# A change to a kernel

A Trainium2 kernel in Tile. Each change is traced through the code before it is run; then its result is given, and at the end why.

## The inputs

From the reference program:

~~~python
D_MODEL = 1024
BATCH = 1
SEQ = 2048
DEPTH = 1
SSM_WIDTH = D_MODEL // 2
SSM_GROUP = 16
SSM_GROUPS = SSM_WIDTH // SSM_GROUP
SSM_STATE = 64
N_HEADS = 8
HEAD_DIM = 64
ATTN_WIDTH = N_HEADS * HEAD_DIM
KV_DIM = HEAD_DIM
IDX_HEADS = 4
IDX_DIM = 64
INDEX_TOPK = 256
Q_BLOCK = 128
N_BRANCH = 2
D_FF = -(-8 * D_MODEL // (3 * 256)) * 256
RMS_EPS = 1e-6
DT_MIN = 1e-3
DT_MAX = 1e-1
IN_SIZES = (SSM_WIDTH, ATTN_WIDTH, KV_DIM, KV_DIM, IDX_HEADS * IDX_DIM, IDX_DIM, IDX_HEADS, N_BRANCH * D_MODEL)
IN_COLS = sum(IN_SIZES)
IN_SPLITS = tuple(int(s) for s in np.cumsum(IN_SIZES)[:-1])
kernel_name = "hybrid_s5_dsa_gated_block"
_drawn_inputs = setup_inputs
def setup_inputs(seed: int = 0) -> dict:
    key = jax.random.key(seed)
    ks = jax.random.split(key, 24)
    f32 = jnp.float32
    nrm = lambda k, shape, s: jax.random.normal(k, shape, f32) * s
    gain = lambda k, shape: 1.0 + 0.02 * jax.random.normal(k, shape, f32)
    Ld = DEPTH
    G, N, P = SSM_GROUPS, SSM_STATE, SSM_GROUP
    a_im = jnp.broadcast_to(math.pi * jnp.arange(N, dtype=f32), (Ld, G, N)) + 0.01 * jax.random.normal(ks[4], (Ld, G, N), f32)
    log_dt = jax.random.uniform(ks[5], (Ld, G), f32, math.log(DT_MIN), math.log(DT_MAX))
    return {
        "x": jax.random.normal(ks[0], (BATCH, SEQ, D_MODEL), f32),
        "norm1_g": gain(ks[1], (Ld, D_MODEL)),
        "w_in": nrm(ks[2], (Ld, D_MODEL, IN_COLS), D_MODEL ** -0.5),
        "A_re": -0.5 + 0.01 * jax.random.normal(ks[3], (Ld, G, N), f32),
        "A_im": a_im,
        "log_dt": log_dt,
        "B_re": nrm(ks[6], (Ld, G, N, P), (2 * P) ** -0.5),
        "B_im": nrm(ks[7], (Ld, G, N, P), (2 * P) ** -0.5),
        "C_re": nrm(ks[8], (Ld, G, P, N), (2 * N) ** -0.5),
        "C_im": nrm(ks[9], (Ld, G, P, N), (2 * N) ** -0.5),
        "D_skip": nrm(ks[10], (Ld, SSM_WIDTH), 1.0),
        "w_glu": nrm(ks[11], (Ld, SSM_WIDTH, SSM_WIDTH), SSM_WIDTH ** -0.5),
        "b_glu": nrm(ks[12], (Ld, SSM_WIDTH), 0.01),
        "q_norm_g": gain(ks[13], (Ld, HEAD_DIM)),
        "k_norm_g": gain(ks[14], (Ld, KV_DIM)),
        "idx_k_norm_g": gain(ks[15], (Ld, IDX_DIM)),
        "w_proj_ssm": nrm(ks[16], (Ld, SSM_WIDTH, D_MODEL), SSM_WIDTH ** -0.5),
        "w_proj_attn": nrm(ks[17], (Ld, ATTN_WIDTH, D_MODEL), ATTN_WIDTH ** -0.5),
        "w_out": nrm(ks[18], (Ld, D_MODEL, D_MODEL), D_MODEL ** -0.5),
        "norm2_g": gain(ks[19], (Ld, D_MODEL)),
        "w_ffn_gate": nrm(ks[20], (Ld, D_MODEL, D_FF), D_MODEL ** -0.5),
        "w_ffn_up": nrm(ks[21], (Ld, D_MODEL, D_FF), D_MODEL ** -0.5),
        "w_ffn_down": nrm(ks[22], (Ld, D_FF, D_MODEL), D_FF ** -0.5),
    }
def setup_inputs(seed=0):
    import zlib
    import numpy as np
    out = dict(_drawn_inputs(seed))
    spreads = {}
    factors = {'norm1_g': 4.854,
     'A_re': 64.0,
     'A_im': 31.952,
     'log_dt': 32.912,
     'B_re': 44.808,
     'B_im': 44.84,
     'C_re': 44.632,
     'C_im': 45.208,
     'b_glu': 46.258,
     'q_norm_g': 8.0,
     'k_norm_g': 8.0,
     'idx_k_norm_g': 8.0,
     'norm2_g': 3.918}
    for name, (base, spread) in spreads.items():
        noise = np.random.default_rng([zlib.crc32(name.encode()), seed]).standard_normal(out[name].shape)
        drawn = base * np.exp(spread * noise) if base else spread * noise
        out[name] = __import__('jax').numpy.asarray(drawn.astype(out[name].dtype))
    for name, factor in factors.items():
        out[name] = (out[name] * factor).astype(out[name].dtype)
    return out
~~~

## The kernel

This version passes the check below. Parts that the changes do not touch are left out, as marked.

~~~python
import math
from collections import deque
from contextlib import ExitStack
import numpy as np
import concourse.bacc as bacc
import concourse.bass as bass
import concourse.tile as tile
from concourse import bass_utils, mybir
from concourse.masks import make_identity
F32 = mybir.dt.float32
F32R = mybir.dt.float32r
BF16 = mybir.dt.bfloat16
# ... lines 13 to 17 left out
PSUM = bass.MemoryType.PSUM
DRAM = bass.MemoryType.DRAM
L = 2048
D = 1024
KD = D // 128
NT = L // 128
HALF = L // 2
# ... lines 25 to 27 left out
IH = 4
# ... lines 29 to 31 left out
G = 32
NST = 64
PG = 16
SW = G * PG
TC = 8
NCH = L // TC
# ... lines 38 to 44 left out
class Pace:
# ... lines 46 to 100 left out
        after = [self.done.get(self.key(z)) for z in aps if z is not out]
        after = [d for d in after if d and (d[1] != eng or eng in ("SP", "DVE", "POOL"))]
# ... lines 103 to 127 left out
    def at(self, eng, *what):
        return lambda: self.when(eng, what) + (None,)
# ... lines 130 to 132 left out
    def idle(self, eng, *what, on=None):
        return lambda: self.when(eng, what) + (on or eng,)
# ... lines 135 to 164 left out
        self.__dict__.update(pace=pace, name=name, eng=eng)
# ... lines 166 to 178 left out
class Pool:
    def __init__(self, pace, pool, bufs):
        self.pace, self.pool, self.bufs, self.last = pace, pool, bufs, {}
    def tile(self, shape, dt, name, tag=None, bufs=None):
        n = bufs or self.bufs
        t = self.pool.tile(shape, dt, name=name, **({} if tag is None else {"tag": tag}),
                           **({} if bufs is None else {"bufs": bufs}))
        q = self.last.setdefault(tag or name, deque())
        if len(q) == n:
            d = self.pace.used.get(q.popleft())
            if d:
                self.pace.used[t.tensor.name] = d
        q.append(t.tensor.name)
        return t
    def free_at(self, tag, bufs=None):
        def time():
            q = self.last.get(tag, ())
            return self.pace.unused(q[0]) if len(q) == (bufs or self.bufs) else 0.0
        return time
class Loader:
    def __init__(self, b, pool, bufs, items):
        self.b, self.pool, self.bufs, self.todo = b, pool, bufs, deque(items)
        self.here, self.count, self.allowed = deque(), 0, 0
        self.fill()
    def fill(self):
        while self.todo and len(self.here) < self.bufs:
            shape, src, dest = self.todo.popleft()
            raw = self.pool.tile(shape, F32, name="raw")
            self.b.nc.sync.dma_start(raw, src)
            self.here.append((raw, dest))
    def split(self):
        raw, dest = self.here.popleft()
# ... lines 211 to 220 left out
        p.spare(lo).tensor_tensor(lo, raw, hi.bitcast(F32), op=ALU.subtract)
# ... lines 222 to 231 left out
class Rings(Loader):
    def __init__(self, b, pool, bufs, items):
        self.pools, self.made, self.gone, self.tiles = {}, {}, {}, {}
        super().__init__(b, pool, bufs, items)
    def ring(self, kind, pool, size, per=1):
# ... lines 237 to 241 left out
    def fill(self):
        while self.todo:
            kind, parts, copy, kept = self.todo[0]
# ... lines 245 to 254 left out
            raw = self.pool.tile([128, 1024], F32, name="raw")
# ... lines 256 to 265 left out
        for copy, w in self.stores:
            self.b.nc.sync.dma_start(copy, w.bitcast(F32))
    def place(self, kind):
        pool, size, per = self.pools[kind]
        q = self.made[kind] % per
        if q == 0:
            self.tiles[kind].append(pool.tile([128, 2, per, 1024], F32R, name="w" + kind))
# ... lines 273 to 277 left out
        pool, size, per = self.pools[kind]
# ... lines 279 to 282 left out
        per = self.pools[kind][2]
# ... lines 284 to 291 left out
class Block:
    def __init__(self, ctx, tc, a, out):
        self.tc, self.a, self.out = tc, a, out
        self.pace = self.nc = nc = Pace(tc.nc)
# ... lines 296 to 304 left out
        self.zeros = c.tile([128, 1], F32, name="zeros")
# ... lines 306 to 309 left out
        self.wi = c.tile([128, NT, IH], F32, name="wi")
# ... lines 311 to 322 left out
    def pool(self, st, name, bufs, space=None, side="left"):
        kw = {} if space is None else {"space": space}
        return Pool(self.pace, st.enter_context(self.tc.tile_pool(name=name, bufs=bufs, side=side,
                                                                 reuse_waits="tile", **kw)), bufs)
# ... lines 327 to 330 left out
        mm(ps, ah, bh, start=start, stop=False)
        mm(ps, ah, bl, start=False, stop=False)
        mm(ps, al, bh, start=False, stop=stop)
# ... lines 334 to 351 left out
    def norm_factor(self, x, sm, jk=None):
# ... lines 353 to 355 left out
        ss = sm.tile([128, 1], F32, name="ss")
# ... lines 357 to 360 left out
    def transpose_tile(self, h, hi, lo, psp, name="tp"):
# ... lines 362 to 370 left out
    def phase1(self, hT, params, after):
        nc, a, at = self.nc, self.a, self.pace.at
        NEVER = ("PE", 1e9, None)
        with ExitStack() as st, ExitStack() as early:
            wp = self.pool(st, "w1", 2, side="right")
            sm = self.pool(st, "sm1", 2, side="right")
            gp = self.pool(st, "gk1", 1, side="right")
# ... lines 378 to 417 left out
            def weights(c0, n):
                w = wp.tile([128, 2, KD, 512], F32R, name="w")
                self.pace.parts[w.tensor.name] = lambda o: o // 512
                def step(k):
                    if not raws:
                        load(k)
                    raw = raws.popleft()
                    lo = nc.vector if not products[0] and k % 2 == 1 else nc.gpsimd
                    self.split(raw[:, :n], w[:, 0, k, :n], w[:, 1, k, :n], nc.vector, lo)
                def load(k, raw=None):
                    raws.append(raw_p.tile([128, 512], F32, name="raw") if raw is None else raw)
# ... lines 429 to 442 left out
            def gemm(w, n, t0, step=1):
# ... lines 444 to 446 left out
                sl = slice(t0, t0 + 128 if step == 1 else HALF, step)
# ... lines 448 to 573 left out
    def kv_post(self, kv, t0, gkk, sm, ps_t):
        nc, at = self.nc, self.pace.at
        N = 2
# ... lines 577 to 579 left out
        ss = sm.tile([128, N, 2], F32, name="kss", bufs=1)
# ... lines 581 to 584 left out
        nc.vector.tensor_reduce(ss, jk, axis=AX.X, op=ALU.add)
# ... lines 586 to 621 left out
    def gates(self, hT, st):
# ... lines 623 to 626 left out
        tiles = []
        def item(ct, b):
            k0, c0 = b * KD // 2, CG + ct * 128
            def dest():
                if b == 0:
                    tiles.append(wp.tile([128, 2, KD, 128], F32R, name="gw"))
# ... lines 633 to 640 left out
        psp = self.pool(st, "gps", 2, PSUM)
# ... lines 642 to 653 left out
        for q, (n, tg) in enumerate(order):
# ... lines 655 to 659 left out
            sl = slice(tg * 512, (tg + 1) * 512)
# ... lines 661 to 676 left out
    def topk(self, st, groups, KL):
        nc, at, idle = self.nc, self.pace.at, self.pace.idle
        sp = self.pool(st, "ts", 1, side="right")
        qp = self.pool(st, "tq", 2, side="right")
        banks = ExitStack()
        psp = self.pool(banks, "tps", 2, PSUM, side="right")
# ... lines 683 to 711 left out
        S = {}
        states = []
        for j, (tiles, wide) in enumerate(groups):
            for i in tiles:
                S[i] = sp.tile([128, (i + 1) * 128], F32, name=f"S{i}")
# ... lines 717 to 799 left out
        for j, (tiles, b) in enumerate(states):
# ... lines 801 to 806 left out
            ss = qp.tile([128, n], F32, name="ssum")
# ... lines 808 to 822 left out
            def sign():
# ... lines 824 to 856 left out
    def attention(self, st, tiles, nP, nT, causal):
        nc, at = self.nc, self.pace.at
# ... lines 859 to 861 left out
        ip = self.pool(st, "ai", 2, side="right")
# ... lines 863 to 883 left out
        def scores(i, hp, q, bias, kk, s):
            W = (i + 1) * 128
            res = []
            for h2 in range(2):
# ... lines 888 to 892 left out
                for c in range(0, W, 512):
                    n = min(512, W - c)
                    yield self.pace.idle("PE", q, bias, kk, ps_l.free_at("lg"), on="DVE")
# ... lines 896 to 900 left out
                    nc.vector.tensor_tensor_reduce(out=P[:, c:c + n], in0=ps[:, :n], in1=bias[:, c:c + n],
                                                   scale=self.rq[:, i, h:h + 1], op0=ALU.add, op1=ALU.min,
# ... lines 903 to 905 left out
                for b in range(0, W, 1024):
                    e = min(W, b + 1024)
                    yield at("ACT", m)
                    nc.scalar.activation(P[:, b:e], P[:, b:e], AF.Exp, bias=m[:, j:j + 1], scale=-1.0,
                                         accum_out=s[:, b // 1024, h:h + 1])
                res.append(P)
            cur[0] = res
        def values(i, hp, res, ya, s, v):
# ... lines 914 to 921 left out
            for k0 in range(0, nk, 2):
                kn = min(2, nk - k0)
                yield at("PE", *res, ps_t.free_at("pt"), tp.free_at("th"), tp.free_at("tl"))
# ... lines 925 to 931 left out
                nc.scalar.copy(th[:, :kn], pt[:, :kn])
                nc.vector.tensor_tensor(tl[:, :kn], pt[:, :kn], th[:, :kn].bitcast(F32), op=ALU.subtract)
# ... lines 934 to 936 left out
                queue.append((th, tl, k0, kn))
# ... lines 938 to 942 left out
            nc.scalar.copy(t, po[64:128])
            for h2 in range(2):
                sl = slice(h2 * 128, (h2 + 1) * 128)
                nc.vector.tensor_tensor(ya[h2 * 64:(h2 + 1) * 64, hp], po[0:64, sl], t[:, sl], op=ALU.add)
        def finish(i, ya, s, hsel):
            if (i + 1) * 128 > 1024:
                nc.vector.tensor_tensor(s[:, 0], s[:, 0], s[:, 1], op=ALU.add)
            yield at("PE", s, ps_l.free_at("lg"))
# ... lines 951 to 956 left out
            yield at("PE", r2, ps_l.free_at("lg"))
# ... lines 958 to 967 left out
            for z, y in enumerate((yh, yl)):
# ... lines 969 to 979 left out
        nc.vector.tensor_tensor(hf, hf, self.ident[:NH, :NH].rearrange("p (a b) -> p a b", b=2)[:, :, :, None]
                                .to_broadcast([NH, NH // 2, 2, 64]), op=ALU.add)
# ... lines 982 to 984 left out
        def score_stream():
            for i in tiles:
                q, bias = qs.popleft(), biases.popleft()
                if i < tiles[-1]:
                    qs.append(load_q(i + 1))
                    if nb > 1:
                        biases.append(load_bias(i + 1))
                ya = sm.tile([128, 4, 128], F32, name="ya")
                s = sm.tile([128, 2, NH], F32, name="s")
                for hp in range(NH // 2):
                    yield from scores(i, hp, q, bias, kk, s)
                    ready.append((i, hp, cur[0], ya, s))
                if i < tiles[-1] and nb == 1:
                    biases.append(load_bias(i + 1))
        def value_stream():
            fin = None
            while True:
                yield lambda: at("PE") if ready else NEVER
                p = ready.popleft()
# ... lines 1004 to 1014 left out
    def exp_parts(self, dv, x, pool, shape, tag):
        ts, stt, tt = dv.tensor_scalar, dv.scalar_tensor_tensor, dv.tensor_tensor
        k, r, p, e, em = (pool.tile(shape, F32, name=f"{tag}{n}") for n in "krpef")
        pw = pool.tile(shape, I32, name=f"{tag}w")
# ... lines 1019 to 1021 left out
        ts(k, k, MAGIC, None, op0=ALU.subtract)
# ... lines 1023 to 1030 left out
        two = pw.bitcast(F32)
        tt(p, p, two, op=ALU.mult)
        tt(e, p, two, op=ALU.add)
        stt(em, two, -1.0, p, op0=ALU.add, op1=ALU.add)
        return e, em
    def sincos(self, dv, x, pool, shape):
        ts, stt, tt = dv.tensor_scalar, dv.scalar_tensor_tensor, dv.tensor_tensor
        k, r, q, s, v = (pool.tile(shape, F32, name=f"sc{n}") for n in "krqsv")
        MAGIC = 12582912.0
        ts(k, x, 0.5 / math.pi, MAGIC, op0=ALU.mult, op1=ALU.add)
        ts(k, k, MAGIC, None, op0=ALU.subtract)
        c1 = 6.28125
        c2 = float(np.float32(round((2 * math.pi - c1) * 2 ** 17) / 2 ** 17))
        c3 = 2 * math.pi - c1 - c2
        stt(r, k, -c1, x, op0=ALU.mult, op1=ALU.add)
        stt(r, k, -c2, r, op0=ALU.mult, op1=ALU.add)
        stt(r, k, -c3, r, op0=ALU.mult, op1=ALU.add)
        ts(r, r, 0.125, None, op0=ALU.mult)
        tt(q, r, r, op=ALU.mult)
        ts(s, q, 1.0 / 362880.0, None, op0=ALU.mult)
        for c in (-1.0 / 5040.0, 1.0 / 120.0, -1.0 / 6.0):
            stt(s, s, c, q, op0=ALU.add, op1=ALU.mult)
        stt(s, s, 1.0, r, op0=ALU.add, op1=ALU.mult)
        ts(v, q, -1.0 / 40320.0, None, op0=ALU.mult)
        for c in (1.0 / 720.0, -1.0 / 24.0, 0.5):
            stt(v, v, c, q, op0=ALU.add, op1=ALU.mult)
        for _ in range(3):
            ts(q, v, -2.0, 2.0, op0=ALU.mult, op1=ALU.add)
            tt(v, s, s, op=ALU.mult)
# ... lines 1060 to 1074 stand in the diff
        dv, sync, cmul = Later(queue, nc.vector), Later(queue, nc.sync), self.cmul
        sh = [128, NS]
        A = {}
        for n in ("A_re", "A_im"):
            A[n] = wk.tile(sh, F32, name=n)
            ap = a[n]
            sync.dma_start(A[n], bass.AP(tensor=ap.tensor, offset=ap.offset, ap=[[1, 128], [128, NS]]))
        dt = wk.tile(sh, F32, name="dt")
        ap = a["log_dt"]
        for g2 in range(2):
            sync.dma_start(dt[g2 * 64:(g2 + 1) * 64],
                              bass.AP(tensor=ap.tensor, offset=ap.offset + g2, ap=[[0, 64], [2, NS]]))
        Ds = pr.tile([32, NS], F32, name="Ds")
        ap = a["D_skip"]
        sync.dma_start(Ds, bass.AP(tensor=ap.tensor, offset=ap.offset, ap=[[1, 32], [32, NS]]))
        B, C, turns = [], [], []
        for n in ("B_re", "B_im"):
            t = wk.tile([128, NS, PG], F32, name=n)
            ap = a[n]
            sync.dma_start(t, bass.AP(tensor=ap.tensor, offset=ap.offset,
                                         ap=[[PG, 128], [128 * PG, NS], [1, PG]]))
            B.append(t)
        for n in ("C_re", "C_im"):
            t = pr.tile([128, NS, PG], F32, name=n)
            ap = a[n]
            for b in range(2):
                raw = wk.tile([128, 2, NST], F32, name=f"{n}{b}")
                for sp in range(8):
# ... lines 1103 to 1112 stand in the diff
        edt, _ = self.exp_parts(dv, dt, wk, sh, "ed")
        dv.tensor_copy(dt, edt)
        x = wk.tile(sh, F32, name="xx")
        dv.tensor_tensor(x, ar, dt, op=ALU.mult)
        mag, em = self.exp_parts(dv, x, wk, sh, "em")
        th = wk.tile(sh, F32, name="th")
        dv.tensor_tensor(th, ai, dt, op=ALU.mult)
        sn, vc = self.sincos(dv, th, wk, sh)
        cs, abr, abi, nr, den, t1, t2, cor, coi = (wk.tile(sh, F32, name=f"p{n}") for n in
                                                  ("cs", "abr", "abi", "nr", "den", "t1", "t2", "cor", "coi"))
        m8 = pr.tile(sh, F32, name="m8")
        dv.tensor_scalar(cs, vc, -1.0, 1.0, op0=ALU.mult, op1=ALU.add)
        dv.tensor_tensor(abr, mag, cs, op=ALU.mult)
        dv.tensor_tensor(abi, mag, sn, op=ALU.mult)
        dv.tensor_tensor(t1, mag, vc, op=ALU.mult)
        dv.tensor_tensor(nr, em, t1, op=ALU.subtract)
        dv.tensor_tensor(t1, ar, ar, op=ALU.mult)
        dv.tensor_tensor(t2, ai, ai, op=ALU.mult)
        dv.tensor_tensor(den, t1, t2, op=ALU.add)
        dv.reciprocal(den, den)
        dv.tensor_tensor(t1, nr, ar, op=ALU.mult)
        dv.tensor_tensor(t2, abi, ai, op=ALU.mult)
        dv.tensor_tensor(t1, t1, t2, op=ALU.add)
        dv.tensor_tensor(cor, t1, den, op=ALU.mult)
        dv.tensor_tensor(t1, abi, ar, op=ALU.mult)
        dv.tensor_tensor(t2, nr, ai, op=ALU.mult)
        dv.tensor_tensor(t1, t1, t2, op=ALU.subtract)
        dv.tensor_tensor(coi, t1, den, op=ALU.mult)
# ... lines 1141 to 1143 left out
        ap_r, ap_i = (pr.tile([128, NS, TC + 1], F32, name=f"pw{n}") for n in "ri")
        ph_r, ph_i = (wk.tile([128, NS, TC + 1], F32, name=f"ph{n}") for n in "ri")
        s1, s2 = (wk.tile([128, NS, 4], F32, name=f"pws{n}") for n in "12")
        for re, im, b_r, b_i in ((ap_r, ap_i, abr, abi), (ph_r, ph_i, cs, sn)):
# ... lines 1148 to 1151 left out
            for n in (1, 2, 4):
                br = re[:, :, n:n + 1].to_broadcast([128, NS, n])
                bi = im[:, :, n:n + 1].to_broadcast([128, NS, n])
                cmul(dv, re[:, :, n + 1:2 * n + 1], im[:, :, n + 1:2 * n + 1], re[:, :, 1:n + 1], im[:, :, 1:n + 1],
                     br, bi, s1[:, :, :n], s2[:, :, :n])
        NW = NCH.bit_length() - 1
        wt = [pr.tile([128, NS, NW], F32, name=f"wt{n}") for n in "ri"]
        for z, w in zip((ph_r, ph_i), wt):
            dv.tensor_copy(w[:, :, 0:1], z[:, :, TC:TC + 1])
        for j in range(NW - 1):
            re, im = (w[:, :, j:j + 1] for w in wt)
            cmul(dv, wt[0][:, :, j + 1:j + 2], wt[1][:, :, j + 1:j + 2], re, im, re, im, s1[:, :, :1], s2[:, :, :1])
        Bb = [pr.tile([128, NS, PG], F32, name=f"Bb{i}") for i in range(2)]
        u1, u2 = (wk.tile([128, NS, PG], F32, name=f"u{n}") for n in "12")
        cr = cor[:, :, None].to_broadcast([128, NS, PG])
        ci = coi[:, :, None].to_broadcast([128, NS, PG])
        cmul(dv, Bb[0], Bb[1], B[0], B[1], cr, ci, u1, u2)
        eye = pr.tile([32, PG], F32, name="eye")
        dv.tensor_tensor(eye, self.ident[:32, 0:PG], self.ident[:32, PG:2 * PG], op=ALU.add)
        queue.extend(turns)
        return m8, ap_r, ap_i, wt, Bb, C, eye, Ds
    def ssm(self, st, params):
        nc, at, cmul = self.nc, self.pace.at, self.cmul
        NBLK, SB = 8, 2
        GB = 2 * SB
        gp, dv = nc.gpsimd, nc.vector
        m8, ap_r, ap_i, wt, Bb, C, eye, Ds = params
        NW = wt[0].shape[2]
        wk = self.pool(st, "swk", 1)
        psp = self.pool(st, "sps", 1, PSUM)
# ... lines 1182 to 1188 stand in the diff
                ss = slice(s0, s0 + SB)
                Gr, Gi = (wk.tile([128, SB, TC + 1, PG], F32, name=f"G{n}", bufs=2) for n in "ri")
# ... lines 1191 to 1232 stand in the diff
                    for g2 in range(2):
                        nc.sync.dma_start(Mv[ta * PG:(ta + 1) * PG, :, g2, ta * PG:],
                                          K0[g2 * PG:(g2 + 1) * PG].rearrange("p s t c -> p s (t c)")
                                          [:, :, :128 - ta * PG])
                ET = wk.tile([128, 2, SB, 128], F32, name="ET", bufs=2)
                for i, E in enumerate((Er, Ei)):
                    yield at("PE", E, psp.free_at("sp"), wk.free_at("ET", 2) if i == 0 else 0.0)
                    ps = psp.tile([128, 512], F32, name="sp")
                    for sp in range(SB):
                        nc.tensor.transpose(ps[:, sp * 128:(sp + 1) * 128],
                                            E[:, sp].rearrange("p t c -> p (t c)"), self.ident)
                    nc.scalar.copy(ET[:, i].rearrange("p s n -> p (s n)"), ps[:, :SB * 128])
# ... lines 1245 to 1257 stand in the diff
            U = wk.tile([128, 2, GB, 128], F32, name="U")
            for ct in range(2):
                nc.sync.dma_start(U[:, ct], self.u_d[ct][:, blk * GB:(blk + 1) * GB].rearrange("c g t p -> c g (t p)"))
            return U
        def solve(blk):
            s0 = blk * SB
            U = Us.popleft()
            yield lambda: at("PE") if made else NEVER
            Gr, Gi, M, ET, pc = made.popleft()
            Ut = wk.tile([128, GB, 2, 128], F32, name="Ut")
            for g in range(0, GB, 2):
                yield at("PE", U, psp.free_at("sp"))
                ps = psp.tile([128, 512], F32, name="sp")
                for q in range(4):
                    nc.tensor.transpose(ps[:, q * 128:(q + 1) * 128], U[:, q % 2, g + q // 2], self.ident)
                nc.scalar.copy(Ut[:, g:g + 2].rearrange("p g a c -> p (g a c)"), ps)
            if blk + 1 < NBLK:
                Us.append(load(blk + 1))
            ee = wk.tile([128, 2, SB, NCH], F32, name="ee")
            e = [ee[:, i] for i in range(2)]
            for sp in range(SB):
                yield at("PE", ET, Ut, psp.free_at("sp"))
                ps = psp.tile([128, 512], F32, name="sp")
                for i in range(2):
                    for g2 in range(2):
                        nc.tensor.matmul(ps[g2 * 64:(g2 + 1) * 64, i * 256:(i + 1) * 256],
                                         ET[:, i, sp, g2 * 64:(g2 + 1) * 64],
                                         Ut[:, sp * 2 + g2].rearrange("p a c -> p (a c)"), start=True, stop=True)
                for i in range(2):
                    nc.scalar.copy(e[i][:, sp], ps[:, i * 256:(i + 1) * 256])
            sct = wk.tile([128, 2, SB, NCH], F32, name="sct")
            sc = [sct[:, i] for i in range(2)]
            yield at("DVE", pc[0], pc[1], ee)
            dv.tensor_tensor(sc[0], e[0], pc[0], op=ALU.mult)
            dv.tensor_tensor(sc[1], e[1], pc[1], op=ALU.mult)
            dv.tensor_tensor(sc[0], sc[0], sc[1], op=ALU.add)
            yield at("DVE")
            dv.tensor_tensor(e[1], e[1], pc[0], op=ALU.mult)
            dv.tensor_tensor(e[0], e[0], pc[1], op=ALU.mult)
            dv.tensor_tensor(e[1], e[1], e[0], op=ALU.subtract)
            yield at("DVE")
            for sp in range(SB):
                dm = m8[:, s0 + sp:s0 + sp + 1].to_broadcast([128, NCH])
                dv.tensor_tensor_scan(e[0][:, sp], dm, sc[0][:, sp], 0.0, op0=ALU.mult, op1=ALU.add)
                dv.tensor_tensor_scan(sc[1][:, sp], dm, e[1][:, sp], 0.0, op0=ALU.mult, op1=ALU.add)
                yield at("DVE")
            yield lambda: at("DVE") if closed[0] == blk else NEVER
            S = wk.tile([128, 2, SB, NCH], F32, name="S")
            Sr, Si = S[:, 0], S[:, 1]
            c1 = slice(0, NCH - 1)
            gp.memset(Sr[:, :, 0:1], 0.0)
            gp.memset(Si[:, :, 0:1], 0.0)
            x1, x2 = sc[0][:, :, c1], e[1][:, :, c1]
            dv.tensor_tensor(x1, e[0][:, :, c1], pc[0][:, :, c1], op=ALU.mult)
            dv.tensor_tensor(x2, sc[1][:, :, c1], pc[1][:, :, c1], op=ALU.mult)
            dv.tensor_tensor(Sr[:, :, 1:], x1, x2, op=ALU.subtract)
            yield at("DVE")
            dv.tensor_tensor(x1, e[0][:, :, c1], pc[1][:, :, c1], op=ALU.mult)
# ... lines 1316 to 1342 stand in the diff
            states.append(Y)
        def gelu(blk, Y):
            y = Y.rearrange("p t a g c -> p t (a g c)")
            z = wk.tile([128, TC, 2 * GB * PG], F32, name="z", tag="S")
            yield at("ACT", Y)
            nc.scalar.activation(z, y, AF.Square, scale=math.sqrt(0.044715))
            yield at("DVE", z)
            dv.scalar_tensor_tensor(z, z, 1.0, y, op0=ALU.add, op1=ALU.mult)
            yield at("ACT", z)
            nc.scalar.activation(z, z, AF.Tanh, scale=math.sqrt(2.0 / math.pi))
            yield at("DVE", z)
            dv.scalar_tensor_tensor(z, z, 1.0, y, op0=ALU.add, op1=ALU.mult)
            yT = wk.tile([128, HALF], F32, name="yT", tag="Y")
            yv = yT.rearrange("p (c t) -> p t c", t=TC)
            for b in range(2):
                yield at("PE", z, psp.free_at("sp"))
                ps = psp.tile([128, 512], F32, name="sp")
                for q in range(4):
                    nc.tensor.transpose(ps[:, q * 128:(q + 1) * 128], z[:, b * 4 + q], self.ident)
                nc.scalar.activation(yv[:, b * 4:(b + 1) * 4], ps.rearrange("p (t c) -> p t c", t=4), AF.Copy, scale=0.5)
            closed[0] += 1
            yield at("SP", yT)
            for ct in range(2):
                nc.sync.dma_start(self.y_d[blk][ct], yT[ct * 64:(ct + 1) * 64])
        states, closed = [], [0]
        Us = deque([load(0)])
        def apply():
            last = []
            for blk in range(NBLK):
                yield from self.pace.among(last + [solve(blk)])
                last = [gelu(blk, states.pop())]
            yield from last[0]
        return self.pace.among([apply(), prepare()])
    def glu(self):
        nc, a, at = self.nc, self.a, self.pace.at
        n = 256
        with ExitStack() as st:
            psp = self.pool(st, "ups", 2, PSUM)
# ... lines 1381 to 1384 left out
            def item(ct):
                def dest():
                    ws.append(wp.tile([128, 2, 4, 128], F32R, name=f"uw{ct}"))
# ... lines 1388 to 1413 left out
            for tb in range(L // n):
                nyp = None
                for ct in range(4):
                    yield at("PE", psp.free_at("u"), ws[ct], p)
                    ps = psp.tile([128, n], F32, name="u")
                    for k in range(4):
                        self.mm3(ps, ws[ct][:, 0, k], ws[ct][:, 1, k], p[:, 0, k], p[:, 1, k], k == 0, k == 3)
                    t = yp.tile([128, n], F32, name="t1")
                    nc.scalar.activation(t, ps, AF.Tanh, bias=bg[:, ct:ct + 1], scale=0.5)
                    nc.vector.scalar_tensor_tensor(t, t, 1.0, yf[:, ct], op0=ALU.add, op1=ALU.mult)
                    act = yp.tile([128, 2, n], F32R, name="ua")
                    nc.scalar.activation(act[:, 0], t, AF.Copy, scale=0.5)
                    nc.vector.scalar_tensor_tensor(act[:, 1], t, 0.5, act[:, 0].bitcast(F32), op0=ALU.mult,
                                                   op1=ALU.subtract)
# ... lines 1428 to 1435 left out
    def weights(self):
        a = self.a
        items = []
        for ct in range(KD):
            items.append(("w", lambda raw, ct=ct: [
                (raw[:, i * 512:(i + 1) * 512].rearrange("p (k c) -> p k c", k=4),
                 a[w][0, :, ct * 128:(ct + 1) * 128].rearrange("(k p) c -> p k c", p=128))
                for i, w in enumerate(("w_proj_ssm", "w_proj_attn"))]))
        for cg in range(4):
            for b in range(2):
                items.append(("w", lambda raw, cg=cg, b=b: [
                    (raw.rearrange("p (k c) -> p k c", k=4),
                     a["w_out"][0, b * 512:(b + 1) * 512, cg * 256:(cg + 1) * 256]
                     .rearrange("(k p) c -> p k c", p=128))]))
        for f in range(NF):
            for w in ("w_ffn_gate", "w_ffn_up"):
                items.append(("w", lambda raw, f=f, w=w: [
                    (raw.rearrange("p (k c) -> p k c", k=KD),
                     a[w][0, :, f * 128:(f + 1) * 128].rearrange("(k p) c -> p k c", p=128))]))
            n = f if f % 2 == 0 else f + 1 if f == NF - 1 else 0
            for q in range(max(n - 2, 0), n):
                items.append(("d", lambda raw, q=q: [(raw, a["w_ffn_down"][0, q * 128:(q + 1) * 128])]))
        copies = [self.dram.tile([128, 2, 1024], F32, name=f"wc{i}") for i in range(len(items))]
        return [(kind, parts, copy, tb > 0) for tb in range(NB) for (kind, parts), copy in zip(items, copies)]
    def load_branch(self, bigp, br, tb):
        z = bigp.tile([128, 2, 4, TB], F32R, name=f"act{br}")
        for k in range(4):
            self.nc.sync.dma_start(z[:, :, k].bitcast(F32), (self.act_d, self.att_d)[br][tb][:, :, k])
        return z
    def block(self, tb, bigp, ld, nps, nd):
        nc, a, at = self.nc, self.a, self.pace.at
# ... lines 1467 to 1470 left out
        NC = 256
        spare = self.pace.spare
        with ExitStack() as st:
            psp = self.pool(st, "fps", nps, PSUM)
            x1 = self.pool(st, "x1", 1).tile([128, nt, D], F32, name="x1")
            more, extra = ExitStack(), []
            def lend():
                if self.spare_banks and not extra:
                    extra.append(self.pool(more, "fpx", self.spare_banks, PSUM))
# ... lines 1480 to 1483 left out
            def bank(short=True):
                lend()
                p = psp
                if extra and short and extra[0].free_at("f")() <= psp.free_at("f")():
                    p = extra[0]
                return p.tile([128, 512], F32, name="f")
            def free():
                return min(p.free_at("f")() for p in [psp] + extra)
            def ready(*w):
                return at("PE", free, *w)
            with ExitStack() as sm:
                mp = self.pool(sm, "mg", 1)
                mg = mp.tile([128, 2, KD, n], F32R, name="mg")
                with ExitStack() as sp:
                    gp = self.pool(sp, "mgate", 2)
                    gates = {}
                    def load_gate(ct, br):
                        if ct < KD:
                            gates[ct, br] = gp.tile([128, n], F32, name=f"g{br}")
                            nc.sync.dma_start(gates[ct, br], self.gate_d[br * KD + ct][hf][:, h0:h0 + n])
# ... lines 1504 to 1506 left out
                    act += [self.load_branch(bigp, br, tb) for br in range(len(act), 2)]
# ... lines 1508 to 1511 left out
                    for q, (ct, br) in enumerate([(0, 0), (1, 0), (0, 1), (1, 1)] +
                                                 [(ct, br) for ct in range(2, KD) for br in range(2)]):
                        w = ld.get("w", 1 if q == 1 else 0)
                        w = w.rearrange("p z a (b k c) -> p (z a) b k c", b=2, k=4)[:, :, br]
                        yield ready(w, act[br])
                        ps = bank()
                        for k in range(4):
                            self.mm3(ps, w[:, 0, k], w[:, 1, k], act[br][:, 0, k], act[br][:, 1, k], k == 0, k == 3)
                            ld.tick()
                        x = gates[ct, br]
                        nc.vector.scalar_tensor_tensor(x, x, 1.0, ps, op0=ALU.add, op1=ALU.mult)
                        if br == 1:
# ... lines 1524 to 1531 left out
                        if q in (4, 6, 8, 10):
                            t = q // 2 - 2
                            nc.sync.dma_start(x1[:, t], a["x"][0, t0 + t * 128:t0 + (t + 1) * 128])
# ... lines 1535 to 1540 left out
                def factor(t):
                    jk = hT[1][:, :, :, n - 128:]
                    ss = fn.tile([128, 1], F32, name=f"ss{t}")
                    rr[t] = fn.tile([128, 1], F32, name=f"rr{t}")
                    nc.scalar.activation(jk, x1[:, t].rearrange("p (z k c) -> p z k c", z=2, c=128), AF.Square,
                                         accum_out=ss)
# ... lines 1547 to 1550 left out
                def turn(t):
                    sl = slice(t * 128, (t + 1) * 128)
                    self.transpose_tile(hs[t], [z[:, 0, :, sl] for z in hT], [z[:, 1, :, sl] for z in hT], psp, "f")
                for cg in range(D // NC):
                    cl = slice(cg * NC, (cg + 1) * NC)
# ... lines 1556 to 1581 left out
                def up0(g, between=()):
                    first[g] = bank(False)
                    sl = slice(g * 256, (g + 1) * 256)
# ... lines 1585 to 1622 left out
            def up(f, acts):
                if f == 0:
# ... lines 1625 to 1628 left out
                    for g, p in enumerate(first):
                        sl = slice(g * 256, (g + 1) * 256)
# ... lines 1631 to 1651 left out
            def down(acts, last):
                w = ld.get("d")
                for t in range(nt):
                    tl = slice(t * 128, (t + 1) * 128)
                    for cg in range(2):
                        cl = slice(cg * 512, (cg + 1) * 512)
# ... lines 1658 to 1671 left out
            for c in range(NF // 2):
                acts = []
                for f in (2 * c, 2 * c + 1):
                    acts.append(ap.tile([128, 2, n], F32R, name="at"))
# ... lines 1676 to 1694 left out
    def run(self):
# ... lines 1696 to 1727 left out
        pr = self.pool(st, "spr", 1)
# ... lines 1729 to 1750 left out
~~~

## The check

Each version is built for the chip and then run in the instruction-level simulator with its race detector on. The run must end, and the outputs must be finite and agree with the reference within bounds. A version can fail by a data race, a semaphore race, a deadlock, NaN or inf, wrong values, a read of memory that it has not written, or a refusal by the build. The simulator fills memory that was never written with NaN and refuses most reads of bytes that still belong to an earlier tile. Tile gives a tile its slot at its first write; tiles of one tag take their slots in the order in which the code first writes them, while other ready work may be reordered; a deadlock over slots is found when the kernel is built.

## Change 1, to the kernel above

~~~diff
--- before.py
+++ after.py
@@ -1060,15 +1060,13 @@
             ts(v, v, 2.0, None, op0=ALU.mult)
             tt(s, s, q, op=ALU.mult)
         return s, v
-    def cmul(self, e, outr, outi, ar, ai, br, bi, t1, t2, neg_i=False):
+    def cmul(self, e, outr, outi, ar, ai, br, bi, t1, t2):
         e.tensor_tensor(t1, ar, br, op=ALU.mult)
         e.tensor_tensor(t2, ai, bi, op=ALU.mult)
         e.tensor_tensor(outr, t1, t2, op=ALU.subtract)
         e.tensor_tensor(t1, ar, bi, op=ALU.mult)
         e.tensor_tensor(t2, ai, br, op=ALU.mult)
         e.tensor_tensor(outi, t1, t2, op=ALU.add)
-        if neg_i:
-            e.tensor_tensor(outi, self.zeros[:, :1].to_broadcast(list(outi.shape)), outi, op=ALU.subtract)
     def ssm_params(self, pr, wk, ps_t, queue):
         nc, a = self.nc, self.a
         NS = G // 2
@@ -1103,10 +1101,11 @@
                     o = ap.offset + (b * 16 + sp * 2) * PG * NST
                     sync.dma_start(raw[sp * PG:(sp + 1) * PG],
                                       bass.AP(tensor=ap.tensor, offset=o, ap=[[NST, PG], [PG * NST, 2], [1, NST]]))
-                def turn(raw=raw, t=t, b=b):
+                def turn(raw=raw, t=t, b=b, sign=-1.0 if n == "C_im" else 1.0):
                     ps = ps_t.tile([128, 512], F32, name="tp")
                     nc.tensor.transpose(ps[:, :128], raw.rearrange("p a n -> p (a n)"), self.ident)
-                    nc.scalar.copy(t[:, b * 8:(b + 1) * 8].rearrange("p s c -> p (s c)"), ps[:, :128])
+                    nc.scalar.activation(t[:, b * 8:(b + 1) * 8].rearrange("p s c -> p (s c)"), ps[:, :128], AF.Copy,
+                                         scale=sign)
                 turns.append(turn)
             C.append(t)
         ar, ai = A["A_re"], A["A_im"]
@@ -1182,7 +1181,22 @@
         NEVER = ("PE", 1e9, None)
         made = deque()
         taken = [0]
+        NS, N0 = G // 2, 32
         def prepare():
+            yield self.pace.idle("POOL")
+            Bk = wk.tile([128, 2, NS, 2, PG], F32, name="Bk")
+            gp.memset(Bk, 0.0)
+            for i in range(2):
+                for g2 in range(2):
+                    pl = slice(g2 * 64, (g2 + 1) * 64)
+                    nc.scalar.copy(Bk[pl, i, :, g2], Bb[i][pl])
+            dd = wk.tile([32, NS, PG], F32, name="dd")
+            gp.tensor_tensor(dd, eye[:, None, :].to_broadcast([32, NS, PG]), Ds[:, :, None].to_broadcast([32, NS, PG]),
+                             op=ALU.mult)
+            Ms = [wk.tile([128, GB, 128], F32, name=f"M{i}") for i in range(2)]
+            for M in Ms:
+                gp.memset(M, 0.0)
+            p0 = [wk.tile([128, NS, N0], F32, name=f"p0{n}") for n in "ri"]
             for blk in range(NBLK):
                 yield lambda: self.pace.idle("POOL") if blk < taken[0] + 2 else NEVER
                 s0 = blk * SB
@@ -1191,42 +1205,35 @@
                 Er, Ei = (wk.tile([128, SB, TC, PG], F32, name=f"E{n}") for n in "ri")
                 t1 = wk.tile([128, SB, TC + 1, PG], F32, name="t1")
                 t2 = wk.tile([128, SB, TC + 1, PG], F32, name="t2")
-                for sp in range(SB):
-                    q = s0 + sp
-                    shp = [128, TC + 1, PG]
-                    pa = [z[:, q, :, None].to_broadcast(shp) for z in (ap_r, ap_i)]
-                    cc = [z[:, q, None, :].to_broadcast(shp) for z in C]
-                    yield self.pace.idle("POOL", ap_i)
-                    cmul(gp, Gr[:, sp], Gi[:, sp], cc[0], cc[1], pa[0], pa[1], t1[:, sp], t2[:, sp], neg_i=True)
-                    shp = [128, TC, PG]
-                    pa = [z[:, q, TC - 1::-1, None].to_broadcast(shp) for z in (ap_r, ap_i)]
-                    bb = [z[:, q, None, :].to_broadcast(shp) for z in Bb]
-                    yield self.pace.idle("POOL")
-                    cmul(gp, Er[:, sp], Ei[:, sp], bb[0], bb[1], pa[0], pa[1], t1[:, sp, :TC], t2[:, sp, :TC])
+                shp = [128, SB, TC + 1, PG]
+                pr, pi = (z[:, ss, :, None].to_broadcast(shp) for z in (ap_r, ap_i))
+                cr, ci = (z[:, ss, None, :].to_broadcast(shp) for z in C)
+                yield self.pace.idle("POOL", ap_i)
+                tt = gp.tensor_tensor
+                tt(t1, cr, pr, op=ALU.mult)
+                tt(t2, ci, pi, op=ALU.mult)
+                tt(Gr, t1, t2, op=ALU.add)
+                tt(t1, ci, pr, op=ALU.mult)
+                tt(t2, cr, pi, op=ALU.mult)
+                tt(Gi, t1, t2, op=ALU.subtract)
+                shp = [128, SB, TC, PG]
+                pa = [z[:, ss, TC - 1::-1, None].to_broadcast(shp) for z in (ap_r, ap_i)]
+                bb = [z[:, ss, None, :].to_broadcast(shp) for z in Bb]
                 yield self.pace.idle("POOL")
-                Bk = wk.tile([128, 2, SB, 2, PG], F32, name="Bk")
-                gp.memset(Bk, 0.0)
-                for i in range(2):
-                    for g2 in range(2):
-                        pl = slice(g2 * 64, (g2 + 1) * 64)
-                        gp.tensor_copy(Bk[pl, i, :, g2], Bb[i][pl, ss])
+                cmul(gp, Er, Ei, bb[0], bb[1], pa[0], pa[1], t1[:, :, :TC], t2[:, :, :TC])
                 yield at("PE", Bk, Gr, Gi, psp.free_at("sp"))
                 ps = psp.tile([128, 512], F32, name="sp")
                 for sp in range(SB):
                     o = ps[:32, sp * 128:(sp + 1) * 128]
-                    nc.tensor.matmul(o, Bk[:, 0, sp].rearrange("p a c -> p (a c)"),
+                    nc.tensor.matmul(o, Bk[:, 0, s0 + sp].rearrange("p a c -> p (a c)"),
                                      Gr[:, sp, :TC].rearrange("p t c -> p (t c)"), start=True, stop=False)
-                    nc.tensor.matmul(o, Bk[:, 1, sp].rearrange("p a c -> p (a c)"),
+                    nc.tensor.matmul(o, Bk[:, 1, s0 + sp].rearrange("p a c -> p (a c)"),
                                      Gi[:, sp, :TC].rearrange("p t c -> p (t c)"), start=False, stop=True)
                 K0 = wk.tile([32, SB, TC, PG], F32, name="K0")
                 nc.scalar.copy(K0.rearrange("p s t c -> p (s t c)"), ps[:32, :SB * 128])
                 yield self.pace.idle("POOL", K0)
-                dd = wk.tile([32, SB, PG], F32, name="dd")
-                gp.tensor_tensor(dd, eye[:, None, :].to_broadcast([32, SB, PG]),
-                                 Ds[:, ss, None].to_broadcast([32, SB, PG]), op=ALU.mult)
-                gp.tensor_tensor(K0[:, :, 0], K0[:, :, 0], dd, op=ALU.add)
-                M = wk.tile([128, GB, 128], F32, name="M", bufs=2)
-                gp.memset(M, 0.0)
+                gp.tensor_tensor(K0[:, :, 0], K0[:, :, 0], dd[:, ss], op=ALU.add)
+                M = Ms[blk % 2]
                 Mv = M.rearrange("p (s a) c -> p s a c", a=2)
                 yield at("SP", K0, M)
                 for ta in range(TC):
@@ -1245,13 +1252,22 @@
                 pc = [wk.tile([128, SB, NCH], F32, name=f"pc{n}", bufs=2) for n in "ri"]
                 t1, t2 = (wk.tile([128, SB, NCH // 2], F32, name=f"pt{n}", tag=f"t{n}") for n in "12")
                 yield self.pace.idle("POOL", wt[1])
-                gp.memset(pc[0][:, :, 0:1], 1.0)
-                gp.memset(pc[1][:, :, 0:1], 0.0)
-                for j in range(NW):
+                if blk == 0:
+                    u1, u2 = (t.rearrange("p s c -> p (s c)").rearrange("p (s c) -> p s c", s=NS) for t in (t1, t2))
+                    gp.memset(p0[0][:, :, 0:1], 1.0)
+                    gp.memset(p0[1][:, :, 0:1], 0.0)
+                for j in range(N0.bit_length() - 1 if blk else 0, NW):
                     n = 1 << j
-                    wr, wi = (z[:, ss, j:j + 1].to_broadcast([128, SB, n]) for z in wt)
-                    cmul(gp, pc[0][:, :, n:2 * n], pc[1][:, :, n:2 * n], pc[0][:, :, :n], pc[1][:, :, :n], wr, wi,
-                         t1[:, :, :n], t2[:, :, :n])
+                    if n < N0:
+                        q, sl, (x1, x2) = p0, slice(0, NS), (u1, u2)
+                    else:
+                        q, sl, (x1, x2) = pc, ss, (t1, t2)
+                    if n == N0:
+                        for z in range(2):
+                            gp.tensor_copy(pc[z][:, :, :N0], p0[z][:, ss])
+                    wr, wi = (z[:, sl, j:j + 1].to_broadcast([128, x1.shape[1], n]) for z in wt)
+                    cmul(gp, q[0][:, :, n:2 * n], q[1][:, :, n:2 * n], q[0][:, :, :n], q[1][:, :, :n], wr, wi,
+                         x1[:, :, :n], x2[:, :, :n])
                     yield self.pace.idle("POOL")
                 made.append((Gr, Gi, M, ET, pc))
         def load(blk):
@@ -1316,27 +1332,19 @@
             dv.tensor_tensor(x2, sc[1][:, :, c1], pc[0][:, :, c1], op=ALU.mult)
             dv.tensor_tensor(Si[:, :, 1:], x1, x2, op=ALU.add)
             yield at("DVE")
-            yield at("POOL", wk.free_at("ee"))
-            F2 = wk.tile([128, 2, SB, 2, 128], F32, name="F2", tag="ee")
-            gp.memset(F2, 0.0)
-            yield at("ACT", F2)
-            for i, z in enumerate((Gr, Gi)):
-                for g2 in range(2):
-                    pl = slice(g2 * 64, (g2 + 1) * 64)
-                    nc.scalar.copy(F2[pl, i, :, g2], z[pl, :, 1:].rearrange("p s t c -> p s (t c)"))
             Y = wk.tile([128, TC, 2, GB, PG], F32, name="Y")
             for ct in range(2):
                 for sp in range(SB):
-                    yield at("PE", F2, S, M, Ut, psp.free_at("sp"))
+                    yield at("PE", S, M, Ut, psp.free_at("sp"))
                     ps = psp.tile([128, 512], F32, name="sp")
                     cl = slice(ct * 128, (ct + 1) * 128)
                     for g2 in range(2):
-                        nc.tensor.matmul(ps[:, g2 * 128:(g2 + 1) * 128], Ut[:, sp * 2 + g2, ct], M[:, sp * 2 + g2],
-                                         start=g2 == 0, stop=False)
-                    nc.tensor.matmul(ps[:, :256], Sr[:, sp, cl], F2[:, 0, sp].rearrange("p a c -> p (a c)"),
-                                     start=False, stop=False)
-                    nc.tensor.matmul(ps[:, :256], Si[:, sp, cl], F2[:, 1, sp].rearrange("p a c -> p (a c)"),
-                                     start=False, stop=True)
+                        pl = slice(g2 * 64, (g2 + 1) * 64)
+                        o = ps[:, g2 * 128:(g2 + 1) * 128]
+                        nc.tensor.matmul(o, Ut[:, sp * 2 + g2, ct], M[:, sp * 2 + g2], start=g2 == 0, stop=False)
+                        for i, (z, c) in enumerate(((Sr, Gr), (Si, Gi))):
+                            nc.tensor.matmul(o, z[pl, sp, cl], c[pl, sp, 1:].rearrange("p t c -> p (t c)"),
+                                             start=False, stop=g2 == i == 1)
                     nc.scalar.copy(Y[:, :, ct, sp * 2:sp * 2 + 2].rearrange("p t g c -> p g t c"),
                                    ps[:, :256].rearrange("p (g t c) -> p g t c", g=2, t=TC))
             taken[0] += 1
~~~

### Trace

1. Hunks in order.
- H1: `neg_i` dropped from `cmul`.
- H2: `turn` stores `C_im` with `scale=-1` through an ACT Copy; tile `t`, PSUM tag "tp".
- H3: `prepare` hoists `Bk` [128,2,16,2,16], `dd` [32,16,16], `Ms` (tags M0, M1) and `p0` [128,16,32]×2, all in `wk`.
- H4: G and E computed for both `sp` at once on POOL; `Bk` indexed `s0+sp`; `dd[:, ss]`; `M = Ms[blk % 2]`, per-block memset gone.
- H5: the first 32 `pc` columns computed once in `p0`; scratch `u1`, `u2` are views of tags t1, t2.
- H6: `F2` (tag "ee") removed; K=64 matmuls on partitions `pl` read `Sr`/`Si` and `Gr`/`Gi` directly into PSUM "sp".

2. H1, H2, H4 signs. The stored `ci` is now −Cim. The old values were Gr = Cr·pr − Ci·pi and Gi = −(Cr·pi + Ci·pr). The new `Gr = cr*pr + ci*pi` = Cr·pr − Ci·pi. The new `Gi = ci*pr − cr*pi` = −Ci·pr − Cr·pi. Both match. `C` is returned to `ssm` and used in the printed lines only here. The ACT Copy reads PSUM and writes SBUF with an immediate scale, both legal for ScalarE.

3. H4 shapes. `pr` is [128,2,9,16] with a zero step last, `cr` has a zero step on the third dim: three free dims, all in SBUF as POOL needs. `TC-1::-1` gives 8 entries against `shp` [128,2,8,16]. The local `pr` shadows nothing, since `ssm` has no pool of that name. `Bk`: the memset covers the whole tile, then ACT copies `Bb[i][pl]` [64,16,16] into `Bk[pl,i,:,g2]` [64,16,16]. Tile orders the POOL write before the ACT writes by tile access. Block 7 reads `s0+sp` = 14, 15 < 16. `dd[:, 14:16]` is [32,2,16], the shape of `K0[:, :, 0]`.

4. H4, `Ms`. The DMAs write `Mv[ta*16:(ta+1)*16, :, g2, ta*16:]`, the same set every block. The columns below `ta*16` keep the one memset's zeros. Can block 2 overwrite M0 before solve(0) reads it? The gate `blk < taken[0] + 2` holds block 2 until `taken[0] += 1`, which follows the last matmul of solve(0). The reads are traced first, so the DMA gets a write-after-read edge on the same tile.

5. H5 loop. NCH = 256, NW = 8, N0 = 32, `N0.bit_length()-1` = 5. Block 0: j = 0..4 (n = 1..16) fill `p0[:, :, 1:32]` for all 16 states; column 0 comes from the two memsets. `u1` is 2×128 = 256 elements seen as [128,16,16], and n ≤ 16 fits. At j = 5, n = 32: `pc[z][:, :, :32]` is copied from `p0[z][:, ss]` [128,2,32], then 32:64 is written. j = 6, 7 reach 256, with `t1[:, :, :128]` in range. Blocks 1..7 start at j = 5 and read `p0`, written wholly in block 0. `wr` broadcasts to `x1.shape[1]` = 16 or 2, agreeing with `sl`. The earlier t1/t2 tiles are last read by the E `cmul`, before the first write of `u1`, so the slot order holds.

6. Space. Added per partition: `Bk` 4096 − 512 B, `dd` 1024 − 128 B, `p0` 4096 B; M stays 2×2048 B; tag "ee" stays 4096 B. Growth is about 8.4 KiB. The pools live beside `swk` are in left-out lines, so no total can be formed.

7. H6 values. Old: `F2` was block-diagonal, so column block g2 got the sum over partitions `pl` only. New: `z[pl, sp, cl]` [64,128] against `c[pl, sp, 1:]` [64, 8×16 = 128] gives the same sum. Both operands start at the same partition, 0 or 64.

8. H6 written-bits, one `ps`. Matmul 1 (g2 = 0, `start=True`) clears the bank's bits on all four quadrants and writes columns 0:128. Matmuls 2 and 3 add there. Matmul 4 (g2 = 1, no start) finds bits clear on 128:256 and overwrites. Matmuls 5 and 6 add; only 6 has `stop`. The Trainium skill, page "PSUM — Partial Sum Buffer", names this idiom for groups on disjoint columns. The arithmetic is right.

9. H6, PE neighbours in one bank. The sequence of row footprints into the single bank of `ps` is:
- 1: rows 0–127 (Ut, M)
- 2, 3: rows 0–63 (K = 64, tile row 0)
- 4: rows 0–127
- 5, 6: rows 64–127 (K = 64, tile row 64)

All outputs span 128 partitions, so all six write the same bank on all four quadrants. The old code had K = 128 throughout, so no row tiles entered this bank. The K0 and `ee` matmuls have full-K operands and at most column tiles.

10. Is that a bank conflict? The same PSUM page states that different row tiles may not access one bank at the same time, that software must synchronise them, and that such writes from row tiles of one tiling mode raised the collision error. Matmuls 2, 3 use row tile 0 and matmuls 5, 6 use row tile 64, both of the 64-row mode, in one PSUM tile. Tile gives two TensorE instructions queue order only, with no semaphore between them, and this case is its stated exception. The `yield at("PE", …)` lines steer trace order and emit no wait.

11. What could separate them? Matmul 4 lies between 3 and 5 and occupies all rows. The Trainium skill, page "TensorE: Matmul & The Clock Gate", states that matmuls start and end in program order, and that matmuls on distinct row groups run concurrently. It also states that one matmul's drain overlaps the next one's fill. In-order completion is not exclusion: nothing states that 3 has finished writing the bank before 5 begins. Matmul 4 shares rows with both neighbours, which makes real overlap of 3 and 5 less likely, but the Trainium skill does not say that a full-array matmul acts as a barrier. The next `ps` waits on the ACT copy through the single "sp" slot, so pairs across `sp` trips are ordered. Inside one trip, no line orders row tile 0 against row tile 64.

12. Removed `F2` block. Gone are the POOL memset, four ACT copies and the wait on the "ee" slot. `Gr`/`Gi` (bufs=2) now live until the last Y matmul; the gate of step 4 keeps block blk+2 from taking the slot earlier in trace order, so no slot cycle forms. The next `ee` waits only on the DVE reads of `e[0]`, all traced before.

13. Weighing. Signs, indices, `p0`, `Ms` and the written-bits close on printed lines. The open item is step 11: writes from two row tiles into one bank with only queue order, first met in solve(0), ct = 0, sp = 0, on every trip after. The interposed full-array matmul may be accepted as separation, in which case the version passes. Space is unquantified. The forecast is a PSUM bank conflict reported as a data race.

Verdict before the run: it fails with a data race (chance of passing: 42 in 100).

### Result

The version failed with a data race.

~~~text
PsumBankConflict: PSUM bank conflict (core 0): PE WRITE(sp_4051) and the earlier PE WRITE(sp_4051) both use PSUM bank 2, partitions 0-31, and nothing orders them: the earlier instruction is PE instruction #1819 and engine PE is only synchronized with PE instructions through #1786. PSUM collision: two Tensor Engine matmuls from different row tiles (stationary operands at SBUF partitions 0 and 64, tiling mode 64x128) write the same PSUM bank quadrant (partitions 0-127 and 0-127) without ordering. The PE array runs different row tiles of one tiling mode concurrently; on trn2 this is NRT error 1004 (PSUM_COLLISION) at 4 or more fp32 columns per matmul and silently wrong sums at 1-2 columns.
Prior Instruction I-4054 :  PE Matmult wait:S[Pool_49]>=188 out=[dt.float32@sp_4051_set:[[512, 128], [1, 128]]] in=[dt.float32@Gi_3341_set+16:[[288, 64], [1, 128]], dt.float32@S_3910_set+512:[[1024, 64], [1, 128]]] start_tensor_calc=False stop_tensor_calc=False tile_size=(64, 128) tile_position=(0, 0) 
Current Instruction I-4056 :  PE Matmult out=[dt.float32@sp_4051_set+128:[[512, 128], [1, 128]]] in=[dt.float32@Gr_3340_set+18448:[[288, 64], [1, 128]], dt.float32@S_3910_set+65536:[[1024, 64], [1, 128]]] start_tensor_calc=False stop_tensor_calc=False tile_size=(64, 128) tile_position=(64, 0) 
~~~

## Trying a fix

Steps 10 and 11 found it: I-4054 (matmul 3, `Gi`, tile position (0, 0)) and I-4056 (matmul 5, `Gr`, (64, 0)) both write `sp_4051`, bank 2. A repair needs a completion wait between the row tiles; a separate `ps` trip per `g2` supplies it without another bank.

~~~diff
--- before.py
+++ after.py
@@ -1336,16 +1336,15 @@
             for ct in range(2):
                 for sp in range(SB):
-                    yield at("PE", S, M, Ut, psp.free_at("sp"))
-                    ps = psp.tile([128, 512], F32, name="sp")
                     cl = slice(ct * 128, (ct + 1) * 128)
                     for g2 in range(2):
+                        yield at("PE", S, M, Ut, psp.free_at("sp"))
+                        ps = psp.tile([128, 512], F32, name="sp")
                         pl = slice(g2 * 64, (g2 + 1) * 64)
-                        o = ps[:, g2 * 128:(g2 + 1) * 128]
-                        nc.tensor.matmul(o, Ut[:, sp * 2 + g2, ct], M[:, sp * 2 + g2], start=g2 == 0, stop=False)
+                        o = ps[:, :128]
+                        nc.tensor.matmul(o, Ut[:, sp * 2 + g2, ct], M[:, sp * 2 + g2], start=True, stop=False)
                         for i, (z, c) in enumerate(((Sr, Gr), (Si, Gi))):
                             nc.tensor.matmul(o, z[pl, sp, cl], c[pl, sp, 1:].rearrange("p t c -> p (t c)"),
-                                             start=False, stop=g2 == i == 1)
-                    nc.scalar.copy(Y[:, :, ct, sp * 2:sp * 2 + 2].rearrange("p t g c -> p g t c"),
-                                   ps[:, :256].rearrange("p (g t c) -> p g t c", g=2, t=TC))
+                                             start=False, stop=i == 1)
+                        nc.scalar.copy(Y[:, :, ct, sp * 2 + g2], o.rearrange("p (t c) -> p t c", t=TC))
             taken[0] += 1
             states.append(Y)
~~~

Each `ps` now holds one full-row matmul and two matmuls of one row tile. The next trip reuses the slot only after the ACT copy, which waits for those matmuls, so the two row tiles are ordered. Trips per block rise from 4 to 8, with no added SBUF or PSUM tag. The copy's shape is [128, 8, 16] on both sides. The remaining risk is a later fault that this early stop hid, such as one in the reuse of `Ms`. Chance of passing: 88 in 100.

The patched version passed the check.

The run confirms that the two row tiles no longer meet in one bank without order, and the check found no later fault behind the first; the patched version was not run on a chip. The patch cures the fault and keeps the direct reads of `Gr` and `Gi`. It gives up filling both column halves of one `ps` before a single copy: the matmuls of `g2=1` now wait for the ACT copy of `g2=0`. A completion wait was not the only possible repair, as the try says: two row tiles that write two different banks would not meet either, though whether a bank is free stands in left-out lines.

## Why change 1 failed

The rule is on the Trainium skill's page "PSUM — Partial Sum Buffer": different row tiles may not write one bank at once, disjoint columns do not help, and software must order them. Before the change `Sr` and `Si` met the block-diagonal `F2` on all 128 partitions, so no row tile wrote this `ps`.

On a chip, overlapping writes of 128 columns would raise error 1004; whether the interposed full-array matmul prevents that overlap was not run.

The trace in hindsight. Steps 9 to 11 decided it: the reported pair is matmuls 3 and 5 of step 9, and the offsets give `ct=0`, `sp=0`. The message does not name the block; solve(0) is likely. The doubt in steps 11 and 13 is settled for the checker: matmul 4 is not accepted as separation. The space doubt of step 6 is settled too, since the failing version built and ran until the conflict, and the patched version passed.

Step 12 is false in "waits only on the DVE reads of `e[0]`". The `ee` tile also holds `e[1]`, used as `x2`, and its last access is the read in `tensor_tensor(Si[:, :, 1:], x1, x2)`.

Steps 4, 10 and 12 rested on left-out `Pace` lines for what the `yield` gates do.

To carry over. When a change replaces a zero-padded K=128 matmul with matmuls on partition slices, list each matmul's start partition and its PSUM tile. Two row tiles of one tiling mode that write the same bank and quadrant with only queue order between them are reported as a conflict, even on disjoint columns and with a full-array matmul between them.
